# A change to a kernel

A Trainium2 kernel in Tile. Each change is traced through the code before it is run; then its result is given, and at the end why.

## The inputs

From the reference program:

~~~python
D_MODEL = 1024
BATCH = 1
SEQ = 1024
DEPTH = 1
CHUNK = 64
Q_BLOCK = 128
PLE_DIM = 256
ROPE_THETA = 10000.0
DA_HEADS = 4
DA_QK_DIM = 64
DA_V_DIM = 128
DA_QK_W = DA_HEADS * 2 * DA_QK_DIM
DA_V_W = DA_HEADS * DA_V_DIM
ML_HEADS = 4
ML_DIM = 128
ML_W = ML_HEADS * ML_DIM
ML_CONV = 4
D_FF = 2816
FF_CONV = 3
EPS = 1e-6
IN_SIZES = (DA_QK_W, DA_QK_W, DA_V_W, 2 * ML_W, ML_W, ML_W, 2 * ML_HEADS, D_MODEL, D_MODEL)
N_IN = DA_QK_W * 2 + DA_V_W + 2 * ML_W + ML_W + ML_W + 2 * ML_HEADS + 2 * D_MODEL
kernel_name = "diffattn_mlstm_gated_hybrid_block"
_first_inputs = setup_inputs
_narrow_inputs = setup_inputs
~~~

The reference program's inputs, by name, type and shape:

~~~text
x: float32 [1, 1024, 1024]
p: float32 [1, 1, 1024, 256]
norm1_g: float32 [1, 1024]
w_in: float32 [1, 1024, 5640]
b_if: float32 [1, 8]
conv_m_w: float32 [1, 4, 1024]
lam_q1: float32 [1, 64]
lam_k1: float32 [1, 64]
lam_q2: float32 [1, 64]
lam_k2: float32 [1, 64]
da_norm_g: float32 [1, 128]
ml_norm_g: float32 [1, 128]
w_ya: float32 [1, 512, 1024]
w_yb: float32 [1, 512, 1024]
w_o: float32 [1, 1024, 1024]
norm2_g: float32 [1, 1024]
w_up: float32 [1, 1024, 5632]
conv_f_w: float32 [1, 3, 2816]
conv_f_b: float32 [1, 2816]
w_down: float32 [1, 2816, 1024]
w_ple: float32 [1, 256, 1024]
w_pg: float32 [1, 1024, 1024]
final_g: float32 [1024]
~~~

## The kernel

This version passes the check below. Parts that the changes do not touch are left out, as marked.

~~~python
import itertools
import math
from contextlib import ExitStack
import numpy as np
import concourse.bass as bass
import concourse.tile as tile
from concourse import mybir
from concourse._compat import with_exitstack
F32 = mybir.dt.float32
F32R = mybir.dt.float32r
AF = mybir.ActivationFunctionType
ALU = mybir.AluOpType
AX = mybir.AxisListType
PSUM = bass.MemoryType.PSUM
DRAM = bass.MemoryType.DRAM
P = 128
D = 1024
S = 1024
HALF = 512
KD = D // P
NTB = S // P
H = 4
CHUNK = 64
PLE = 256
D_FF = 2816
NFF = D_FF // P
PLE_TOK = 384
PLE_CHUNKS = ((640, 1024), (256, 640), (0, 256))
FF_GROUPS = (4, 4, 3)
# ... lines 30 to 36 stand in the diff
LATE_O = True
LATE_D = True
WARM = 12
HI_ACT = (1, 3, 5)
SS_CUT = 6
LO_M = "DDDDDDD"
LO_O = "DDDDDDD"
LO_UP = "DDDDDDD"
LO_DOWN = "DDDDDDD"
EPS = 1e-6
LAM_INIT = 0.8 - 0.6 * math.exp(-0.3 * 0)
NEG = -3.0e38
MASKED = -1.0e30
T_Q, T_K, T_VA, T_QM, T_KM, T_VM, T_OM, T_GA, T_GB = 0, 4, 8, 12, 16, 20, 24, 28, 36
_VEC_COLS = {}
_vec_n = 0
for _name, _w in (
    ("g1", KD), ("g2", KD), ("gf", KD),
# ... lines 55 to 61 left out
def block_kernel(ctx: ExitStack, tc: tile.TileContext, a: dict, out: bass.AP):
    nc = tc.nc
    PE, ACT, DVE, POOL, SP = nc.tensor, nc.scalar, nc.vector, nc.gpsimd, nc.sync
    cst = ctx.enter_context(tc.tile_pool(name="cst", bufs=1))
    wp = ctx.enter_context(tc.tile_pool(name="wp", bufs=3))
    xp = ctx.enter_context(tc.tile_pool(name="xp", bufs=16))
    ps_ctx = ExitStack()
    pools = {}
    def psum_phase(tag, **bufs):
        ps_ctx.close()
        pools.clear()
        for kind, n in bufs.items():
            pools[kind] = ps_ctx.enter_context(tc.tile_pool(name=f"ps_{kind}_{tag}", bufs=n, space=PSUM))
    psum_phase("a", big=2, acc=2, mid=2)
    drp = ctx.enter_context(tc.tile_pool(name="drp", bufs=1, space=DRAM))
    vec = cst.tile([P, N_VEC], F32, tag="vec", name="vec")
    SP.dma_start(out=vec, in_=a["vecs"])
    ident = cst.tile([P, P], F32, tag="ident", name="ident")
    ones = cst.tile([P, P], F32, tag="ones", name="ones")
    DVE.memset(ones, 1.0)
    mhalf = cst.tile([P, NTB], F32, tag="mhalf", name="mhalf")
    DVE.memset(mhalf, -0.5)
    def v(name, i=0, n=1):
        lo = _VEC_COLS[name][0] + i
        return vec[:, lo:lo + n]
    def acc(name):
        return pools["acc"].tile([P, HALF], F32, tag="acc", name=name)
    def mid(name):
        if "mid" not in pools:
            return acc(name)
        return pools["mid"].tile([P, HALF], F32, tag="mid", name=name)
    def big(name):
        return pools["big"].tile([P, S], F32, tag="big", name=name)
# ... lines 95 to 97 left out
    def split(hi, lo, src, scale=None, lo_eng=None):
        if scale is None:
            ACT.activation(out=hi, in_=src, func=AF.Copy)
            (lo_eng or DVE).tensor_tensor(out=lo, in0=src, in1=hi.bitcast(F32), op=ALU.subtract)
        else:
            ACT.activation(out=hi, in_=src, func=AF.Copy, scale=scale)
            DVE.scalar_tensor_tensor(
                out=lo, in0=src, scalar=scale, in1=hi.bitcast(F32), op0=ALU.mult, op1=ALU.subtract)
    def load_w(dram, k0, k1, lo_eng=None):
        pieces = []
        for k in range(k0, k1, 4):
            n = min(4, k1 - k)
            wf = wp.tile([P, 4, P], F32, tag="wf", name="wf")[:, :n]
            wh = wp.tile([P, 4, P], F32R, tag="wh", name="wh")[:, :n]
            wl = wp.tile([P, 4, P], F32R, tag="wl", name="wl")[:, :n]
            SP.dma_start(out=wf, in_=dram[:, k:k + n, :])
            split(wh, wl, wf, lo_eng=lo_eng)
            pieces += [(wh[:, i], wl[:, i]) for i in range(n)]
        return pieces
    def cut(rhs, c):
        return [(xh[:, c], xl[:, c]) for xh, xl in rhs]
    def gemm_part(w, rhs, ps, first=True, last=True):
        n = len(w)
        for k in range(n):
            wh, wl = w[k]
            xh, xl = rhs[k]
            PE.matmul(ps, wh, xh, start=(first and k == 0), stop=False)
            PE.matmul(ps, wh, xl, start=False, stop=False)
            PE.matmul(ps, wl, xh, start=False, stop=(last and k == n - 1))
        return ps
    def gemm(w, rhs, name, evict, wide=False):
        pw = big(name) if wide else None
        for half in range(2):
            c = half_slice(half)
            evict(half, c, gemm_part(w, cut(rhs, c), pw[:, c] if wide else acc(name)))
    def rms_cols(ss, dst, tbs, name):
        pcol = mid(f"pcol_{name}")
        n = len(tbs)
        for i, tb in enumerate(tbs):
            for q, part in enumerate(ss):
                PE.matmul(pcol[:, i:i + 1], part[:, i * P:(i + 1) * P], ones[:, 0:1], start=(q == 0), stop=(q == len(ss) - 1))
        ms = cst.tile([P, NTB], F32, tag="rms_ms", name="ms")
        DVE.tensor_scalar(out=ms[:, :n], in0=pcol[:, :n], scalar1=1.0 / D, scalar2=EPS, op0=ALU.mult, op1=ALU.add)
        POOL.tensor_tensor(out=dst[:, tbs[0]:tbs[0] + n], in0=ms[:, :n], in1=mhalf[:, :n], op=ALU.pow)
    def rms_diag(cols, tbs, pbc):
        for i, tb in enumerate(tbs):
            dg = cst.tile([P, P], F32, tag="rms_dg", name="dg", bufs=2)
            DVE.tensor_scalar(out=dg, in0=ident, scalar1=cols[:, tb:tb + 1], scalar2=None, op0=ALU.mult)
            PE.matmul(pbc[:, i * P:(i + 1) * P], ones, dg, start=True, stop=True)
    def rms_bcast(cols, tbs, dst, name):
        for q in range(0, len(tbs), 4):
            pbc = mid(f"pbc_{name}")
            rms_diag(cols, tbs[q:q + 4], pbc)
            n = len(tbs[q:q + 4])
            ACT.activation(out=dst[:, q * P:(q + n) * P], in_=pbc[:, :n * P], func=AF.Copy)
# ... lines 153 to 158 stand in the diff
    first = {T_Q: [], T_K: []}
    xg = []
    with tc.tile_pool(name="ld", bufs=3) as ld:
        ss = [ld.tile([P, S], F32, tag=f"ss{q}", name="ss1", bufs=1) for q in range(2)]
        for k in range(KD):
            xt = ld.tile([P, S], F32, tag="xt", name="xt", bufs=6)
            SP.dma_start(out=xt, in_=a["xT"][k * P:(k + 1) * P, :])
            for t, k0 in {0: ((T_Q, 0), (T_K, 0)), 1: ((T_Q, 4),), 2: ((T_K, 4),)}.get(k, ()):
# ... lines 167 to 172 stand in the diff
                ACT.activation(out=hi, in_=xt, func=AF.Copy, scale=v("g1", k))
            else:
                DVE.tensor_scalar(out=hi, in0=xt, scalar1=v("g1", k), scalar2=None, op0=ALU.mult)
            DVE.scalar_tensor_tensor(out=lo, in0=xt, scalar=v("g1", k), in1=hi.bitcast(F32),
                                     op0=ALU.mult, op1=ALU.subtract)
            if k in (0, SS_CUT):
                ACT.activation(out=ss[k > 0], in_=xt, func=AF.Square)
            else:
                sq = ld.tile([P, S], F32, tag="sq", name="sq")
                ACT.activation(out=sq, in_=xt, func=AF.Square)
                part = ss[k > SS_CUT]
                DVE.tensor_tensor(out=part, in0=part, in1=sq, op=ALU.add)
            xg.append((hi, lo))
        ahead = {}
        for t in (T_Q, T_K):
            pw = big("ps_k") if t == T_K else None
            ahead[t] = [gemm_part(first[t], cut(xg, half_slice(half)),
                                  pw[:, half_slice(half)] if pw is not None else acc("ps_q"))
# ... lines 191 to 197 stand in the diff
            z_w[t] = load_w(a["w_in"][t], 0, KD)
    def z_tile(t, name, evict):
        if t in ahead:
            for half, ps in enumerate(ahead.pop(t)):
                evict(half, half_slice(half), ps)
            return
# ... lines 204 to 237 stand in the diff
    HS, XS, ES = "h", "X", "e"
    slot_pools = {XS: xp}
    def tt(eng, out, in0, in1, op):
        eng.tensor_tensor(out=out, in0=in0, in1=in1, op=op)
    def copy(out, ps):
        ACT.activation(out=out, in_=ps, func=AF.Copy)
    def slot_tile(tag, shape, name):
        return slot_pools[tag].tile(shape, F32R, tag=tag, name=name)
    def combo(tag, name):
        t = slot_tile(tag, [P, S], name)
        return t[:, H0], t[:, H1]
    def new_blocks(n=KD // 2):
        return {m: [None] * n for m in BLOCKS}
    def put(blocks, name, i, src, tag, lo_eng):
        blocks[name][i] = combo(tag, name)
        split(*blocks[name][i], src, lo_eng=lo_eng)
    def w_split(src, lo_eng):
        n = src.shape[1]
        wh = wp.tile([P, 4, P], F32R, tag="wh", name="wh")[:, :n]
        wl = wp.tile([P, 4, P], F32R, tag="wl", name="wl")[:, :n]
        split(wh, wl, src, lo_eng=lo_eng)
        return [(wh[:, k], wl[:, k]) for k in range(n)]
    def ws(n, name):
        return wp.tile([P, 4, P], F32, tag="wf", name=name)[:, :n]
    def left_operands(jobs):
        for src1, src2, n, engs, order in jobs:
            if src2 is None:
                for blk in order:
                    yield load_pre((src1, blk), n)
                continue
            def load(src):
                t = wr.tile([P, 4, P], F32, tag="wr", name="wr")[:, :n]
                SP.dma_start(out=t, in_=src)
# ... lines 271 to 276 left out
            for blk in order:
# ... lines 278 to 286 left out
                yield w_split(src, POOL if engs[BLOCKS_BY_USE.index(blk)] == "P" else DVE)
    left, w_queue = [], []
    def next_w():
        while len(w_queue) < 3:
            w_queue.append(next(left[0], None))
        return w_queue.pop(0)
    def start_products(jobs):
        left[:] = [left_operands(jobs)]
        w_queue[:] = [next(left[0]) for _ in range(2)]
    def products(blocks, order=BLOCKS_BY_USE):
        bank = {b: acc(b) for b in ("b2", "b3", "b4")}
        for blk in order:
# ... lines 299 to 302 left out
            for k in range(n):
                (wh, wl), (xh, xl) = w[k], rhs[k]
                PE.matmul(bank[b], wh, xh, start=(k == 0 and not more), stop=False, **kw)
                PE.matmul(bank[b], wh, xl, start=False, stop=False, **kw)
                PE.matmul(bank[b], wl, xh, start=False, stop=(k == n - 1), **kw)
            yield blk, bank[b]
    def normed_blocks(blocks, src, gain, norm=True):
        hs = []
        for i in range(KD):
            hs.append(xp.tile([P, S], F32, tag=XS, name="hs"))
            if src is None:
                SP.dma_start(out=hs[i], in_=a["xT"][i * P:(i + 1) * P, :])
        def normed(i, c):
            if not norm:
                if c == H0:
                    ACT.activation(out=hs[i][:, c], in_=src[i][:, c], func=AF.Copy, scale=v(gain, i))
# ... lines 319 to 321 left out
            DVE.scalar_tensor_tensor(out=hs[i][:, c], in0=(src or hs)[i][:, c], scalar=v(gain, i), in1=rstd[:, c],
# ... lines 323 to 343 left out
        def step_5():
            t4 = []
            for i in range(4):
                t4.append(wp.tile([P, HALF], F32, tag="wf", name="t4"))
# ... lines 348 to 357 left out
    def mlstm_gates(at):
        small = at.tile([P, HALF], F32, tag="sw", name="gsmall", bufs=1)
        wgf = small[:, 0:64].rearrange("p (k g) -> p k g", k=KD)
        SP.dma_start(out=wgf, in_=a["w_g"])
        wg = at.tile([P, S], F32R, tag="e", name="wg", bufs=4)
        POOL.memset(wg.bitcast(F32), 0.0)
        wg = wg.rearrange("p (k c) -> p k c", k=KD)
        split(wg[:, :, 0:8], wg[:, :, 8:16], wgf)
        g16 = at.tile([16, S], F32, tag="raw", name="g16", bufs=2)
        for half in range(2):
            c = half_slice(half)
            pgt = acc("pg")
            for k in range(KD):
                PE.matmul(pgt, wg[:, k, :], xg[k][0][:, c], start=(k == 0), stop=False)
                PE.matmul(pgt, wg[:, k, :], xg[k][1][:, c], start=False, stop=(k == KD - 1))
            ACT.activation(out=g16[:, c], in_=pgt[0:16, :], func=AF.Copy)
        pg = mid("pgT")
        for tb in range(NTB):
            PE.transpose(pg[:, tb * 16:(tb + 1) * 16], g16[:, tb * P:(tb + 1) * P], ident[0:16, 0:16])
        gl = small[:, 64:128].rearrange("p (t g) -> p t g", t=NTB)
        gc = small[:, 128:192].rearrange("p (g t) -> p g t", g=8)
        pgv = pg[:, :NTB * 16].rearrange("p (t g) -> p t g", t=NTB)
        ACT.activation(out=gl, in_=pgv[:, :, 8:16], func=AF.Copy)
        DVE.tensor_tensor(out=gl, in0=pgv[:, :, 0:8], in1=gl, op=ALU.add)
        DVE.tensor_tensor(
            out=gc, in0=gl.rearrange("p t g -> p g t"),
            in1=rcol.unsqueeze(1).to_broadcast([P, 8, NTB]), op=ALU.mult)
        rows_t = at.tile([32, S], F32, tag="raw", name="rows", bufs=2)
        rows = [rows_t[:, i * P:(i + 1) * P] for i in range(6)]
        gcf = small[:, 128:192]
        pr = mid("pr")
        PE.transpose(pr[0:32, 0:P], gcf[:, 0:32], ident)
        PE.transpose(pr[0:32, P:2 * P], gcf[:, 32:64], ident)
        ig, fx = rows[0], rows[1]
        DVE.tensor_scalar(out=ig, in0=pr[0:32, 0:P], scalar1=v("bi")[0:32], scalar2=None, op0=ALU.add)
        DVE.tensor_scalar(out=fx, in0=pr[0:32, P:2 * P], scalar1=v("bf")[0:32], scalar2=None, op0=ALU.add)
        y, z, z2, pz = rows[2:6]
        DVE.scalar_tensor_tensor(out=y, in0=fx, scalar=-1.0, in1=fx, op0=ALU.mult, op1=ALU.max)
        ACT.activation(out=y, in_=y, func=AF.Exp, scale=-1.0)
        DVE.tensor_scalar(out=z, in0=y, scalar1=2.0, scalar2=None, op0=ALU.add)
        DVE.reciprocal(out=z, in_=z)
        DVE.tensor_tensor(out=z, in0=z, in1=y, op=ALU.mult)
        DVE.tensor_tensor(out=z2, in0=z, in1=z, op=ALU.mult)
        DVE.tensor_scalar(out=pz, in0=z2, scalar1=1.0 / 15.0, scalar2=None, op0=ALU.mult)
        for d in (13, 11, 9, 7, 5, 3):
            DVE.scalar_tensor_tensor(out=pz, in0=pz, scalar=1.0 / d, in1=z2, op0=ALU.add, op1=ALU.mult)
        DVE.scalar_tensor_tensor(out=pz, in0=pz, scalar=1.0, in1=z, op0=ALU.add, op1=ALU.mult)
        DVE.tensor_scalar(out=fx, in0=fx, scalar1=0.0, scalar2=None, op0=ALU.min)
        DVE.scalar_tensor_tensor(out=fx, in0=pz, scalar=-2.0, in1=fx, op0=ALU.mult, op1=ALU.add)
        b, u, ml = rows[2], rows[0], rows[3]
        DVE.tensor_tensor_scan(out=b, data0=ones[0:32, :], data1=fx, initial=0.0, op0=ALU.mult, op1=ALU.add)
        DVE.tensor_tensor(out=u, in0=ig, in1=b, op=ALU.subtract)
        DVE.tensor_tensor_scan(out=ml, data0=u, data1=u, initial=NEG, op0=ALU.max, op1=ALU.max)
        pl = mid("pl")
        PE.transpose(pl[0:1, 0:32], ml[:, P - 1:P], ident[0:32, 0:32])
        PE.transpose(pl[0:1, 32:64], b[:, P - 1:P], ident[0:32, 0:32])
        el = small[0:1, 192:256]
        DVE.tensor_copy(out=el, in_=pl[0:1, 0:64])
        mp = rows_t[0:1, 6 * P:6 * P + 32]
        DVE.memset(mp, 0.0)
        for h in range(H):
            DVE.tensor_tensor_scan(
                out=mp[:, h * 8 + 1:h * 8 + 8], data0=el[:, h * 8:h * 8 + 7],
                data1=el[:, 32 + h * 8:32 + h * 8 + 7], initial=0.0, op0=ALU.max, op1=ALU.add)
        pc = mid("pc")
        PE.matmul(pc[0:32, 0:1], mp, ones[0:1, 0:1], start=True, stop=True)
        mpc = at.tile([32, 1], F32, tag="cc", name="mpc", bufs=3)
        DVE.tensor_copy(out=mpc, in_=pc[0:32, 0:1])
        nm_, bm, wi, em, wk = rows[4], rows[5], rows[1], rows[5], rows[2]
        DVE.tensor_scalar(out=nm_, in0=ml, scalar1=mpc, scalar2=-1.0, op0=ALU.max, op1=ALU.mult)
        DVE.tensor_tensor(out=bm, in0=b, in1=nm_, op=ALU.subtract)
        ACT.activation(out=wi, in_=nm_, func=AF.Exp, bias=mpc)
        ACT.activation(out=em, in_=bm, func=AF.Exp, scale=-1.0)
        ACT.activation(out=wk, in_=u, func=AF.Exp, bias=nm_[:, P - 1:P])
        SP.dma_start(out=bc_d[0], in_=nm_)
        SP.dma_start(out=bc_d[1], in_=wi)
        pt = mid("pt")
# ... lines 435 to 449 stand in the diff
        dram_tiles(*d) for d in (("ao", H), ("hm", H - 1), ("ya", KD), ("ga", KD), ("gb", KD)))
    def load_split_to(hi, lo, src, lo_eng):
        for c in (H0, H1):
            raw = lo[:, c].bitcast(F32)
            SP.dma_start(out=raw, in_=src[:, c])
            split(hi[:, c], lo[:, c], raw, lo_eng=lo_eng)
        return hi, lo
    ao_hl = []
    def ao_load(h, halves=(0, 1)):
        ao_hl.append([qk_tile(n) for n in ("hi", "lo")])
        for half in halves:
            c = half_slice(half)
            SP.dma_start(out=ao_hl[h][1][:, c].bitcast(F32), in_=ao_d[h][:, c])
    def ao_split(h, half):
        hi, lo = (t[:, half_slice(half)] for t in ao_hl[h])
        split(hi, lo, lo.bitcast(F32))
    pre_d = {}
    def load_pre(key, n):
        wh, wl = (wp.tile([P, 4, P], F32R, tag=t, name=t)[:, :n] for t in ("wh", "wl"))
        for q, t in enumerate((wh, wl)):
            SP.dma_start(out=t.bitcast(F32), in_=pre_d[key][:, q, :n])
        return [(wh[:, k], wl[:, k]) for k in range(n)]
    with tc.tile_pool(name="att", bufs=1) as at:
        sc_ = at.tile([P, 256], F32, tag="raw", name="lamv", bufs=2)
        SP.dma_start(out=sc_, in_=a["lam"].partition_broadcast(P))
        tab_c = at.tile([P, S], F32, tag="tabc", name="tab_c")
        tab_s = at.tile([P, S], F32, tag="tabs", name="tab_s")
        SP.dma_start(out=tab_c, in_=a["rope_c"])
        SP.dma_start(out=tab_s, in_=a["rope_s"])
        lp = at.tile([P, 2, 64], F32, tag="oh", name="lp", bufs=2)
        lr = at.tile([P, 2], F32, tag="lr", name="lr")
        lv = sc_.rearrange("p (m two d) -> p m two d", m=2, two=2)
        DVE.tensor_tensor(out=lp, in0=lv[:, :, 0, :], in1=lv[:, :, 1, :], op=ALU.mult)
        DVE.tensor_reduce(out=lr, in_=lp, axis=AX.X, op=ALU.add)
        ACT.activation(out=lr, in_=lr, func=AF.Exp)
        neglam = at.tile([P, 1], F32, tag="neglam", name="neglam")
        DVE.tensor_tensor(out=neglam, in0=lr[:, 1:2], in1=lr[:, 0:1], op=ALU.subtract)
        DVE.tensor_scalar(out=neglam, in0=neglam, scalar1=-LAM_INIT, scalar2=None, op0=ALU.add)
        def raw_tile(name="raw"):
            return at.tile([P, S], F32, tag="raw", name=name, bufs=2)
        UP, DN = slice(0, 64), slice(64, 128)
        def rope_evict(scale, split_parts):
            raw = raw_tile()
            def evict(half, c, ps):
                sw = at.tile([P, HALF], F32, tag="sw", name="sw", bufs=1)
                r = raw[:, c]
                DVE.scalar_tensor_tensor(out=r, in0=ps, scalar=scale, in1=rstd[:, c], op0=ALU.mult, op1=ALU.mult)
                for g in range(4):
                    o = g ^ 1
                    SP.dma_start(out=sw[g * 32:(g + 1) * 32, :], in_=raw[o * 32:(o + 1) * 32, c])
                DVE.tensor_tensor(out=r, in0=r, in1=tab_c[:, c], op=ALU.mult)
                DVE.tensor_tensor(out=sw, in0=sw, in1=tab_s[:, c], op=ALU.mult)
                DVE.tensor_tensor(out=r, in0=r, in1=sw, op=ALU.add)
                split_parts(raw, c)
            return evict
        qs, ks, vas = {}, {}, {}
        def make_q(h):
            qh, ql = qs[h] = qk_tile("qh"), qk_tile("ql")
            def parts(rt, c):
                split(qh[:, c], ql[:, c], rt[:, c])
            yield from z_tile(T_Q + h, "ps_q", rope_evict(0.125, parts))
        def make_k(h):
            kh, kl = ks[h] = qk_tile("kh"), qk_tile("kl")
# ... lines 513 to 526 stand in the diff
            def raw_of(src):
                t = tile_of()[:, :src.shape[1]]
                SP.dma_start(out=t, in_=src)
                return t
            def put_ahead(key, t):
                n = t.shape[1]
                hi = tile_of(F32R)[:, :n]
                split(hi, t.bitcast(F32R), t)
                pre_d[key] = drp.tile([P, 2, n, P], F32, tag="pre" + "_".join(map(str, key)), name="pre")
                for q, part in enumerate((hi.bitcast(F32), t)):
                    SP.dma_start(out=pre_d[key][:, q], in_=part)
            for name, n in (("w_ya", 4), ("w_yb", 4), ("w_ple", 2)):
                for j in range(KD):
                    put_ahead((name, j), raw_of(a[name][j][:, :n]))
                    yield
            for name, u1, u2 in (("w_up", a["w_up"][0], a["w_up"][NFF]),
                                 ("w_down", a["w_down"][0], a["w_down"][KD // 2])):
                A11, A12, A21, A22 = u1[:, :4], u1[:, 4:8], u2[:, :4], u2[:, 4:8]
                for blk, srcs in (("B11", (A11,)), ("T1", (A21, A22)), ("T2", (A21, A22, A11)), ("B21", (A12,)),
                                  ("T3", (A21, A11)), ("B22", (A21, A22, A11, A12)), ("T4", (A22,))):
                    t = raw_of(srcs[0])
                    for i, src in enumerate(srcs[1:]):
# ... lines 549 to 557 left out
                    yield
        def norm_tail(h, oh, s2, half):
# ... lines 560 to 563 left out
            po = mid("po")
            for i in range(4):
                PE.transpose(po[:, i * P:(i + 1) * P], oh[:, i, :], ident)
            if (h, half) == (H - 1, 1):
                hi, lo = (t[:, H1] for t in ao_hl[h])
                split(hi, lo, po, scale=v("gda"))
                return
            o = oh.rearrange("p a b -> p (a b)")
            ACT.activation(out=o, in_=po, func=AF.Copy, scale=v("gda"))
            SP.dma_start(out=ao_d[h][:, half_slice(half)], in_=o)
        tails = []
        acc4 = []
        if True:
            def weights(h, qb):
# ... lines 578 to 580 left out
                rs = at.tile([P, 2], F32, tag="rsum", name="rsum", bufs=3)
                nm = at.tile([P, 2], F32, tag="nmax", name="nmax", bufs=3)
                def scores(o, n0, n1):
                    terms = (qh, kh), (qh, kl), (ql, kh)
                    for i, (q_, k_) in enumerate(terms):
                        for m, r in enumerate((UP, DN)):
                            PE.matmul(o[m], q_[r, qc], k_[r, n0:n1], start=(i == 0), stop=(i == len(terms) - 1))
                def expo(m, e, s_):
                    ACT.activation(out=e, in_=s_, func=AF.Exp, bias=nm[:, m:m + 1], scale=1.0,
                                   accum_out=rs[:, m:m + 1])
                if nk <= HALF:
                    ps = big("ps_s").rearrange("p (m k) -> p m k", m=2)
# ... lines 593 to 595 left out
                    et = at.tile([P, S], F32, tag="e", name="e", bufs=4)
# ... lines 597 to 599 left out
                else:
                    pss, es = [big("ps_s") for _ in range(2)], []
# ... lines 602 to 604 left out
                    for m, ps in enumerate(pss):
                        DVE.memset(ps[0:CHUNK, nk - CHUNK:nk], NEG)
                        DVE.tensor_reduce(out=nm[:, m:m + 1], in_=ps[:, :nk], axis=AX.X, op=ALU.max, negate=True)
                        et = at.tile([P, S], F32, tag="e", name="e", bufs=4)
                        expo(m, et[:, :nk], ps[:, :nk])
                        es.append(et[:, :nk])
                return es, rs
            def transposed(es, rs, qb):
                rr = at.tile([P, 2], F32, tag="rr", name="rr", bufs=3)
                DVE.reciprocal(out=rr, in_=rs)
                cc = at.tile([P, 1], F32, tag="cc", name="cc", bufs=3)
# ... lines 616 to 618 left out
                wT = at.tile([P, S], F32, tag="wT", name="wT", bufs=2)
                for j0 in range(0, qb + 1, 4):
                    j1 = min(qb + 1, j0 + 4)
                    pt = mid("pt")
                    for j in range(j0, j1):
                        PE.transpose(pt[:, (j - j0) * P:(j - j0 + 1) * P], es[0][:, j * P:(j + 1) * P], ident)
                    ACT.activation(out=wT[:, j0 * P:j1 * P], in_=pt[:, :(j1 - j0) * P], func=AF.Copy)
                return es, rr, wT
            def values(h, qb, es, rr, wT):
                va = vas[h]
                pav = mid("pav")
                for j in range(qb + 1):
                    PE.matmul(pav[:, :P], wT[:, j * P:(j + 1) * P], va[:, j, :], start=(j == 0), stop=(j == qb))
                i = qb % 4
                if i == 0:
                    acc4[:] = [at.tile([P, 4, P], F32, tag="oh", name="oh", bufs=2),
                               at.tile([P, 4], F32, tag="s2", name="s2", bufs=2)]
                oh, s2 = acc4
                DVE.tensor_scalar(out=oh[:, i, :], in0=pav[:, :P], scalar1=rr[:, 0:1], scalar2=None, op0=ALU.mult)
                ACT.activation(out=es[0][:, 0:P], in_=oh[:, i, :], func=AF.Square, accum_out=s2[:, i:i + 1])
                if i == 3:
                    tails.append((h, oh, s2, qb // 4))
                if tails and i == 1:
                    norm_tail(*tails.pop())
# ... lines 643 to 653 stand in the diff
        for (h, qb), nxt in zip(blocks, blocks[1:] + [None]):
            if qb == 0:
                if h == H - 1:
                    mlstm_gates(at)
            if w is None:
# ... lines 659 to 669 stand in the diff
                    ao_load(qb)
                elif qb < 6:
                    ao_split(qb // 2 - 1, qb % 2)
            w = w_next
        ao_load(H - 2)
        ao_load(H - 1, (0,))
        for _ in ahead_steps:
            pass
        pull(steps, 4)
        norm_tail(*tails.pop())
        for _ in steps:
# ... lines 681 to 686 stand in the diff
    zb = new_blocks()
    with tc.tile_pool(name="yp", bufs=4) as yp:
        def y_a(js, bank):
            ws = [load_pre(("w_ya", j), 4) for j in js]
            ps = [[bank("ps_ya") for _ in range(2)] for _ in js]
            for h in range(H):
                for w, banks in zip(ws, ps):
                    for half, ps_ in enumerate(banks):
                        gemm_part(w[h:h + 1], cut(ao_hl[h:h + 1], half_slice(half)), ps_, first=h == 0, last=h == H - 1)
            for j, banks in zip(js, ps):
                for half, ps_ in enumerate(banks):
                    t = yp.tile([P, HALF], F32, tag="yo", name="ya")
                    copy(t, ps_)
                    SP.dma_start(out=ya_d[j][:, half_slice(half)], in_=t)
        steps = normed_blocks(zb, None, "g1")
        y_a((0, 1), acc)
        steps[0]()
        steps[1]()
        for j in range(2, KD):
            y_a((j,), mid if j % 4 > 1 else acc)
            if j in (2, 3):
                steps[j]()
        steps[4]()
    aop_ctx.close()
    GATE_PAIRS = [(T_GA + 4, T_GA + 5), (T_GA + 6, T_GA + 7)] + [(T_GB + j, T_GB + j + 1) for j in range(0, KD, 2)]
    pair_jobs = [(T_QM, T_KM), GATE_PAIRS[0]]
    for h in range(H):
        pair_jobs.append((T_OM + h, T_GA + h))
        if h + 1 < H:
            pair_jobs.append((T_QM + h + 1, T_KM + h + 1))
        pair_jobs += GATE_PAIRS[h + 1:h + 2] if h + 1 < H else GATE_PAIRS[h + 1:]
    start_products([(a["w_in"][t1], a["w_in"][t2], 4, LO_M, BLOCKS_BY_USE) for t1, t2 in pair_jobs])
    hm_hl = [], []
    merged = new_blocks()
    mw_ctx = ExitStack()
    mw = mw_ctx.enter_context(tc.tile_pool(name="mw", bufs=4))
    mask = mw.tile([P, P], F32, tag="mask", name="mask", bufs=1)
    SP.dma_start(out=mask, in_=a["mask"])
    def work(name, w=S, dtype=F32):
        return mw.tile([P, w], dtype, tag="m", name=name)
    def s_tile(tag, bufs=1):
# ... lines 728 to 730 left out
        for blk, ps in products(blocks):
# ... lines 732 to 739 left out
    def make_qk(h):
        cvs = [mw.tile([P, S], F32, tag="cv", name="cv", bufs=3) for _ in range(2)]
# ... lines 742 to 770 left out
    def gate_out(t, half, val):
        c = half_slice(half)
        if t < T_GB:
            y = s_tile("sg", 2)
            SP.dma_start(out=y, in_=ya_d[t - T_GA][:, c])
            tt(DVE, val, val, y, ALU.mult)
        SP.dma_start(out=(ga_d[t - T_GA] if t < T_GB else gb_d[t - T_GB])[:, c], in_=val)
    def gate_pair(t1, t2, om=None):
        def ready(row, half, t):
            if row == 0 and om is not None:
# ... lines 781 to 786 left out
    def mlstm_head(h):
        v1 = v1s[h]
# ... lines 789 to 791 left out
        SP.dma_start(out=wb, in_=bc_d[1, g, :].rearrange("c t -> (c t)").partition_broadcast(P))
        dec = mw.tile([P, NTB], F32, tag="dec", name="dec", bufs=2)
        DVE.tensor_copy(out=dec, in_=wb.rearrange("p (c t) -> p c t", c=NTB)[:, :, P - 1])
        DVE.tensor_tensor(out=wb, in0=wb, in1=qT, op=ALU.mult)
        xb = work("xb")
        SP.dma_start(out=xb, in_=bc_d[0, g, :].rearrange("c t -> (c t)").partition_broadcast(P))
        xv = xb.rearrange("p (c t) -> p c t", c=NTB)
        DVE.tensor_tensor(out=xv, in0=xv, in1=mask.unsqueeze(1).to_broadcast([P, NTB, P]), op=ALU.add)
        for c in range(NTB):
            ACT.activation(out=xv[:, c, :], in_=xv[:, c, :], func=AF.Exp, bias=mg[:, 0, h * 8 + c:h * 8 + c + 1])
        kw = work("kw")
        for half in range(2):
            hs = half_slice(half)
            pS, pk = acc("pS"), acc("pk")
            for c in range(4):
                cs, cg = slice(c * P, (c + 1) * P), slice((4 * half + c) * P, (4 * half + c + 1) * P)
                PE.matmul(pS[:, cs], kT[:, cg], qT[:, cg], start=True, stop=True)
                PE.transpose(pk[:, cs], kT[:, cg], ident)
# ... lines 810 to 813 left out
        num = work("num", NTB * (P + 1)).rearrange("p (c e) -> p c e", c=NTB)
        C = None
        for c in range(NTB):
            cs = slice(c * P, (c + 1) * P)
            pn = mid("pn")
            PE.matmul(pn[:, :P + 1], xb[:, cs], v1[:, c, :], start=True, stop=(c == 0))
            if c:
                PE.matmul(pn[:, :P + 1], wb[:, cs], C, start=False, stop=True)
            ACT.activation(out=num[:, c, :], in_=pn[:, :P + 1], func=AF.Copy)
            if c < NTB - 1:
                pc = mid("pc")
                PE.matmul(pc[:, :P + 1], kw[:, cs], v1[:, c, :], start=True, stop=True)
# ... lines 826 to 832 left out
        def col(name):
            return mw.tile([P, NTB], F32, tag=name, name=name, bufs=2)
        rd, mu, var = col("rd"), col("mu"), col("var")
        DVE.scalar_tensor_tensor(out=rd, in0=num[:, :, P], scalar=-1.0, in1=num[:, :, P], op0=ALU.mult, op1=ALU.max)
        DVE.tensor_tensor(out=rd, in0=rd, in1=mg[:, 2, g], op=ALU.max)
        DVE.reciprocal(out=rd, in_=rd)
        DVE.tensor_reduce(out=mu, in_=num[:, :, 0:P], axis=AX.X, op=ALU.add)
        DVE.tensor_scalar(out=mu, in0=mu, scalar1=-1.0 / P, scalar2=None, op0=ALU.mult)
        DVE.tensor_tensor(out=num[:, :, 0:P], in0=num[:, :, 0:P],
                          in1=mu.unsqueeze(2).to_broadcast([P, NTB, P]), op=ALU.add)
        DVE.tensor_tensor(out=num[:, :, 0:P], in0=num[:, :, 0:P],
                           in1=rd.unsqueeze(2).to_broadcast([P, NTB, P]), op=ALU.mult)
        for c in range(NTB):
            ACT.activation(out=xb[:, c * P:(c + 1) * P], in_=num[:, c, 0:P], func=AF.Square, accum_out=var[:, c:c + 1])
        DVE.tensor_scalar(out=var, in0=var, scalar1=1.0 / P, scalar2=EPS, op0=ALU.mult, op1=ALU.add)
        POOL.tensor_tensor(out=var, in0=var, in1=mhalf, op=ALU.pow)
        DVE.tensor_tensor(out=num[:, :, 0:P], in0=num[:, :, 0:P],
                           in1=var.unsqueeze(2).to_broadcast([P, NTB, P]), op=ALU.mult)
        return num
    def mlstm_out(h, num):
        om = vmp.tile([P, NTB, P + 1], F32, tag="vm", name="om").rearrange("p a b -> p (a b)")[:, 0:S]
        gate_pair(T_OM + h, T_GA + h, om)
        for half in range(2):
            pt = mid("pt")
            for i in range(4):
                PE.transpose(pt[:, i * P:(i + 1) * P], num[:, half * 4 + i, 0:P], ident)
            c = half_slice(half)
            DVE.scalar_tensor_tensor(out=om[:, c], in0=pt, scalar=v("gml"), in1=om[:, c], op0=ALU.mult, op1=ALU.mult)
            if h < H - 1:
                SP.dma_start(out=hm_d[h][:, c], in_=om[:, c])
# ... lines 863 to 865 left out
    for h in range(H):
        num = mlstm_head(h)
        om = mlstm_out(h, num)
        if h + 1 < H:
            qks.append(make_qk(h + 1))
            gate_pair(*GATE_PAIRS[h + 1])
    for h in range(H - 1):
        hi = mw.tile([P, S], F32R, tag="cv", name="hmh", bufs=3)
        lo = vmp.tile([P, NTB, P + 1], F32R, tag="vm", name="hml").rearrange("p a b -> p (a b)")[:, 0:S]
        load_split_to(hi, lo, hm_d[h], DVE)
        for c, parts in zip((H0, H1), hm_hl):
            parts.append((hi[:, c], lo[:, c]))
    lo = work("hml", dtype=F32R)
    for c, parts in zip((H0, H1), hm_hl):
        hi = mw.tile([P, HALF], F32R, tag="sg", name="hmh", bufs=2)
        split(hi, lo[:, c], om[:, c], lo_eng=DVE)
        parts.append((hi, lo[:, c]))
    for pair in GATE_PAIRS[H:]:
        gate_pair(*pair)
# ... lines 885 to 887 left out
    def lo_eng(k):
        return POOL if (LO_YB, LO_YB_LAST)[n >= KD - 2][k] == "P" else DVE
    for n, j in enumerate(OUT_ORDER):
        i = j % 4
        m = work("mg")
        SP.dma_start(out=m, in_=gb_d[j])
        gs = [s_tile(t) for t in (("s1", "u2") if n % 2 == 0 else ("s5", "c"))]
        for half in range(2):
            SP.dma_start(out=gs[half], in_=ga_d[j][:, half_slice(half)])
# ... lines 897 to 899 left out
        def evict(half, c, ps):
            tt(DVE, m[:, c], ps, m[:, c], ALU.mult)
            tt(DVE, m[:, c], gs[half], m[:, c], ALU.add)
            if n % 2 == 0 and half == 0:
                put(merged, "B11", i, k1[:, H0], next(slots), lo_eng(0))
            elif n % 2 == 0:
                tt(DVE, k1[:, H0], k1[:, H1], k1[:, H0], ALU.subtract)
                put(merged, "T1", i, k1[:, H0], next(slots), lo_eng(1))
            elif half == 1:
                tt(DVE, k1[:, H0], k2[:, H1], k1[:, H0], ALU.subtract)
                put(merged, "T2", i, k1[:, H0], next(slots), lo_eng(2))
                tt(DVE, k1[:, H1], k2[:, H1], k1[:, H1], ALU.subtract)
                put(merged, "T3", i, k1[:, H1], next(slots), lo_eng(3))
                put(merged, "B22", i, k2[:, H1], next(slots), lo_eng(4))
                if last:
                    tt(DVE, k1[:, H0], k2[:, H0], k1[:, H0], ALU.subtract)
                    put(merged, "T4", i, k1[:, H0], next(slots), lo_eng(6))
            else:
                put(merged, "B21", i, k2[:, H0], next(slots), lo_eng(5))
                if not last:
                    tt(DVE, k1[:, H0], k2[:, H0], k1[:, H0], ALU.subtract)
                    put(merged, "T4", i, k1[:, H0], next(slots), lo_eng(6))
        last = LATE_O and n == KD - 1
        w = load_pre(("w_yb", j), 4)
        if n == KD - 1:
            start_products([(a["w_o"][j], a["w_o"][j + 4], 4, LO_O, o_order(j)) for j in range(KD // 2)])
        for half in (1, 0) if n % 2 and not last else (0, 1):
            evict(half, half_slice(half), gemm_part(w, hm_hl[half], acc("ps_yb")))
    mw_ctx.close()
    vmp_ctx.close()
    xr = ctx.enter_context(tc.tile_pool(name="xr", bufs=6))
    xr0 = ctx.enter_context(tc.tile_pool(name="xr0", bufs=2, side="right"))
    x1 = [None] * KD
    ff_ctx = ExitStack()
    ff = ff_ctx.enter_context(tc.tile_pool(name="ff", bufs=2, side="right"))
    ss2 = ff.tile([P, S], F32, tag="ac", name="ss2", bufs=3)
    def half_of(tag, bufs=2, dtype=F32):
# ... lines 937 to 943 left out
    for j in range(KD // 2):
        for q in (j, j + 4):
            x1[q] = (xr if j else xr0).tile([P, S], F32, tag="x1", name="x1")
            SP.dma_start(out=x1[q], in_=a["xT"][q * P:(q + 1) * P, :])
        for blk, ps in products(merged, o_order(j)):
# ... lines 949 to 959 left out
        if j == 1:
            tags = (("s1", 1), ("u2", 1)), (("s5", 2), ("s5", 2))
            for k in range(PLE // P):
                ph.append([])
                for half in range(2):
                    if k == 0:
                        hi, lo = (half_of(*t, dtype=F32R) for t in tags[half])
                    else:
                        t = ff.tile([P, S], F32R, tag="ac", name="ph", bufs=3)
                        hi, lo = t[:, H0], t[:, H1]
                    t = wp.tile([P, HALF], F32, tag="wf", name="pf")
                    SP.dma_start(out=t, in_=a["pT"][k * P:(k + 1) * P, half_slice(half)])
                    split(hi, lo, t)
                    ph[k].append((hi, lo))
    pd = [drp.tile([P, S], F32, tag=f"pd{j}", name=f"pd{j}") for j in range(PLE_EARLY)]
# ... lines 975 to 979 left out
    for n, f0 in zip(FF_GROUPS, f0s):
        jobs += [(a["w_down"][j][:, f0:f0 + 2 * n, :], a["w_down"][j + KD // 2][:, f0:f0 + 2 * n, :], n, LO_DOWN, down_order(j, f0))
                 if j or f0 else ("w_down", None, n, LO_DOWN, down_order(j, f0)) for j in range(KD // 2)]
    def ple_early(j):
# ... lines 984 to 986 left out
        for half in range(2):
            ps = gemm_part(w, [p[half] for p in ph], acc("ps_p"))
            t = wr.tile([P, HALF], F32, tag="wr", name="pp")
            copy(t, ps)
            SP.dma_start(out=pd[j][:, half_slice(half)], in_=t)
            yield
    gd = [{m: drp.tile([P, HALF], F32, tag=f"gd{i}{m}", name=f"gd{i}{m}") for m in BLOCKS} for i in range(NFF // 2)]
    def up_pair(t, ff, rest, after):
        ac = ff.tile([P, S], F32, tag="ac", name="ac", bufs=3)
        ar0 = ff.tile([P, 2 + HALF], F32, tag="ar", name="ar0")
        ar1 = ff.tile([P, 2 + HALF], F32, tag="ar", name="ar1")
        def conv(half, ar):
            o = ac[:, half_slice(half)]
            ACT.activation(out=o, in_=ar[:, 2:], func=AF.Identity, scale=v("cf", t * 3 + 2), bias=v("cb", t))
# ... lines 1001 to 1006 left out
        for blk, ps in products(hb):
# ... lines 1008 to 1011 left out
            elif blk == "T2":
                copy(u2, ps)
                while rest:
                    rest.pop()()
            elif blk == "B21":
                tt(DVE, ar0[:, 2:], ps, s1, ALU.add)
                tt(DVE, ar0[:, 2:], ar0[:, 2:], rstd[:, H0], ALU.mult)
            elif blk == "T3":
                tt(DVE, s5, ps, s5, ALU.add)
            elif blk == "B22":
                tt(DVE, ar1[:, 2:], ps, u2, ALU.add)
                tt(DVE, ar1[:, 2:], ar1[:, 2:], rstd[:, H1], ALU.mult)
# ... lines 1024 to 1026 left out
        def finish(part=None):
# ... lines 1028 to 1034 left out
            tt(DVE, ac, ac, rstd, ALU.mult)
            g = gd[t // 2]
            def store(m, src):
                SP.dma_start(out=g[m], in_=src)
            if t % 2 == 0:
# ... lines 1040 to 1042 left out
                even.append(ac)
            else:
                p = even.pop()
# ... lines 1046 to 1053 left out
        rest.append(finish)
# ... lines 1055 to 1058 left out
    def build(gi, m):
        for k in range(FF_GROUPS[gi]):
            hi, lo = gblocks[gi][m][k] = combo(group_slots[gi].pop(0), m)
            raw = lo.bitcast(F32)
            SP.dma_start(out=raw, in_=gd[f0s[gi] // 2 + k][m])
            split(hi, lo, raw, lo_eng=DVE)
    even, rest = [], []
    early = itertools.chain(*(ple_early(j) for j in range(PLE_EARLY)))
    hb = new_blocks()
    steps = normed_blocks(hb, x1, "g2", norm=False)
    next(early)
    steps[0]()
    rms_cols([ss2], rcol, ALL_TB, "n2")
    steps[1]()
    for _ in range(2):
        next(early)
    rms_bcast(rcol, ALL_TB, rstd, "n2")
    steps[2]()
    for _ in early:
        pass
    for t in range(NFF):
        if t == 0:
            up_pair(t, ff, rest, lambda m: dict(zip(("B11", "T1"), steps[3:])).get(m, lambda: None)())
# ... lines 1082 to 1086 left out
    x2 = [None] * KD
    def split_x2(j, half):
        c = half_slice(half)
        if x2[j] is None:
            x2[j] = [slot_tile(x2_slots.pop(0), [P, S], "x2") for _ in range(2)]
# ... lines 1092 to 1095 left out
        for blk, ps in products(gblocks[gi], down_order(j, f0s[gi])):
# ... lines 1097 to 1111 left out
    with tc.tile_pool(name="fin", bufs=2) as fp:
        def load_wpg(j):
            hi, lo = (slot_tile(wpg_slots.pop(0), [P, KD, P], "wpg") for _ in range(2))
            for k in range(0, KD, 4):
                wf = wp.tile([P, 4, P], F32, tag="wf", name="wf")
# ... lines 1117 to 1161 left out
        for _ in pending:
# ... lines 1163 to 1175 left out
def _layout(inp):
    f = {k: np.asarray(x) for k, x in inp.items()}
    w_in = f["w_in"][0]
# ... lines 1179 to 1184 left out
    def put(name, arr):
        lo, hi = _VEC_COLS[name]
# ... lines 1187 to 1207 left out
        "w_in": _tiles(w_main),
# ... lines 1209 to 1231 left out
~~~

## The check

Each version is built for the chip and then run in the instruction-level simulator with its race detector on. The run must end, and the outputs must be finite and agree with the reference within bounds. A version can fail by a data race, a semaphore race, a deadlock, NaN or inf, wrong values, a read of memory that it has not written, or a refusal by the build. The simulator fills memory that was never written with NaN and refuses most reads of bytes that still belong to an earlier tile. Tile gives a tile its slot at its first write; tiles of one tag take their slots in the order in which the code first writes them, while other ready work may be reordered; a deadlock over slots is found when the kernel is built.

## Change 1, to the kernel above

~~~diff
--- before.py
+++ after.py
@@ -30,7 +30,7 @@
 PLE_EARLY = 8
 OUT_ORDER = (0, 4, 1, 5, 2, 6, 3, 7)
 Z_STEP = 2
-PULLS = (1, 2, 0)
+PULLS = ((2, 2, 0), (1, 2, 0), (1, 2, 0), (1, 1, 0))
 PULL_START = 2
 LO_YB = "DDDDDDD"
 LO_YB_LAST = "DDDDDDD"
@@ -153,6 +153,47 @@
     ALL_TB = list(range(NTB))
     rstd = cst.tile([P, S], F32, tag="rstd", name="rstd1")
     rcol = cst.tile([P, NTB], F32, tag="rcol", name="rcol")
+    vmp_ctx = ExitStack()
+    vmp = vmp_ctx.enter_context(tc.tile_pool(name="vmp", bufs=4, side="right"))
+    v1s = []
+    aop_ctx = ExitStack()
+    NQK = 8
+    qkp = aop_ctx.enter_context(tc.tile_pool(name="qkp", bufs=NQK, side="right"))
+    def qk_tile(name):
+        return qkp.tile([P, S], F32R, tag="qk", name=name)
+    vw_ctx = ExitStack()
+    vwp = vw_ctx.enter_context(tc.tile_pool(name="vwp", bufs=4, side="right"))
+    v_w = {}
+    def v_load(t):
+        v_w[t] = []
+        for k in (0, 4):
+            hi, lo = (vwp.tile([P, 4, 2, P], F32R, tag="vw", name=n) for n in ("vwh", "vwl"))
+            for i in range(2):
+                SP.dma_start(out=lo[:, :, i].bitcast(F32), in_=a["w_in"][t + i][:, k:k + 4, :])
+            v_w[t].append((hi, lo))
+    def v_split(t):
+        for hi, lo in v_w[t]:
+            split(hi, lo, lo.bitcast(F32))
+    def v_pair(t, name, outs, wide=False):
+        w = v_w.pop(t)
+        for tb in range(NTB):
+            if not wide:
+                ps = acc(name)[:, 0:2 * P]
+            else:
+                if tb % 4 == 0:
+                    pw = big(name)
+                ps = pw[:, tb % 4 * 2 * P:(tb % 4 + 1) * 2 * P]
+            for k in range(KD):
+                hi, lo = (q[:, k % 4].rearrange("p a b -> p (a b)") for q in w[k // 4])
+                xh, xl = (q[:, tb * P:(tb + 1) * P] for q in xg[k])
+                PE.matmul(ps, xh, hi, start=(k == 0), stop=False)
+                PE.matmul(ps, xh, lo, start=False, stop=False)
+                PE.matmul(ps, xl, hi, start=False, stop=(k == KD - 1))
+                if k == 3:
+                    yield
+            for i, out_ in enumerate(outs(tb)):
+                ACT.activation(out=out_, in_=ps[:, i * P:(i + 1) * P], func=AF.Copy, scale=rcol[:, tb:tb + 1])
+            yield
     warm = mid("warm")
     for _ in range(WARM):
         PE.matmul(warm[:, :P], ones, ones, start=True, stop=True)
@@ -167,6 +208,8 @@
                 first[t] += load_w(a["w_in"][t], k0, k0 + 4, lo_eng=DVE)
             if k == 3:
                 SP.dma_start(out=ident, in_=a["ident"])
+            if k == 6:
+                v_load(T_VA)
             hi = xp.tile([P, S], F32R, tag="X", name="xh")
             lo = xp.tile([P, S], F32R, tag="X", name="xl")
             if k in HI_ACT:
@@ -191,7 +234,8 @@
                         for half in range(2)]
         rms_cols(ss, rcol, ALL_TB, "n1")
         rms_bcast(rcol, ALL_TB, rstd, "n1")
-    z_order = [T_VA] + [t + h for h in range(1, H) for t in (T_Q, T_K, T_VA)] + [T_VM + h for h in range(H)]
+    v_split(T_VA)
+    z_order = [t + h for h in range(1, H) for t in (T_Q, T_K)]
     z_w = {}
     def load_z(t):
         if t in z_order and t not in z_w:
@@ -204,34 +248,17 @@
         load_z(t)
         w = z_w.pop(t)
         z_order.remove(t)
-        wide = big(name) if t == T_VA else None
         for half in range(2):
             if half and z_order:
                 load_z(z_order[0])
             c = half_slice(half)
-            ps = acc(name) if wide is None else wide[:, c]
+            ps = acc(name)
             for k in range(0, KD, Z_STEP):
                 last = k + Z_STEP == KD
                 gemm_part(w[k:k + Z_STEP], cut(xg[k:k + Z_STEP], c), ps, first=k == 0, last=last)
                 if last:
                     evict(half, c, ps)
                 yield
-    def tok_tile(t, tmp, tk, name):
-        later = []
-        def evict(half, c, ps):
-            fm = tmp()
-            DVE.tensor_tensor(out=fm[:, c], in0=ps, in1=rstd[:, c], op=ALU.mult)
-            later.append((half, fm))
-        for _ in z_tile(t, f"ps_{name}", evict):
-            yield
-            while later:
-                half, fm = later.pop()
-                pt = mid("pt")
-                for i in range(4):
-                    PE.transpose(pt[:, i * P:(i + 1) * P], fm[:, (half * 4 + i) * P:(half * 4 + i + 1) * P], ident)
-                ACT.activation(
-                    out=tk[:, half * 4:half * 4 + 4, 0:P],
-                    in_=pt.rearrange("p (a b) -> p a b", a=4), func=AF.Copy)
     BLOCKS_BY_USE = ("B11", "T1", "T2", "B21", "T3", "B22", "T4")
     BLOCKS_BY_BUILD = ("B11", "T1", "B21", "T2", "B22", "T3", "T4")
     BLOCKS = ("B11", "T1", "T2", "B21", "T3", "B22", "T4")
@@ -435,15 +462,7 @@
         for i, r in enumerate((u, wk, em)):
             PE.transpose(pt[:, i * 32:(i + 1) * 32], r, ident[0:32, 0:32])
         ACT.activation(out=mg.rearrange("p a b -> p (a b)"), in_=pt[:, 0:96], func=AF.Copy)
-    vmp_ctx = ExitStack()
-    vmp = vmp_ctx.enter_context(tc.tile_pool(name="vmp", bufs=4, side="right"))
-    v1s = []
-    aop_ctx = ExitStack()
-    NQK = 8
-    qkp = aop_ctx.enter_context(tc.tile_pool(name="qkp", bufs=NQK, side="right"))
-    def qk_tile(name):
-        return qkp.tile([P, S], F32R, tag="qk", name=name)
-    PRE = 4
+    PRE = 2
     def dram_tiles(name, n):
         return [drp.tile([P, S], F32, tag=f"{name}{j}", name=f"{name}{j}") for j in range(n)]
     ao_d, hm_d, ya_d, ga_d, gb_d = (
@@ -513,14 +532,23 @@
             def parts(rt, c):
                 split(kh[:, c], kl[:, c], rt[:, c])
             yield from z_tile(T_K + h, "ps_k", rope_evict(1.0, parts))
-        def make_va(h):
-            vas[h] = at.tile([P, NTB, P], F32, tag="va", name="va", bufs=4)
-            yield from tok_tile(T_VA + h, raw_tile, vas[h], "va")
+        def make_va(h, wide=False):
+            for i in range(2):
+                vas[h + i] = at.tile([P, NTB, P], F32, tag="va", name="va", bufs=4)
+            yield from v_pair(T_VA + h, "ps_va", lambda tb: [vas[h + i][:, tb, :] for i in range(2)], wide)
         def make_v1(h):
-            v1 = vmp.tile([P, NTB, P + 1], F32, tag="vm", name="v1")
-            v1s.append(v1)
-            yield from tok_tile(T_VM + h, raw_tile, v1, "v1")
-            DVE.memset(v1[:, :, P:P + 1], 1.0)
+            for _ in range(2):
+                v1s.append(vmp.tile([P, NTB, P + 1], F32, tag="vm", name="v1"))
+            pair = v1s[h:h + 2]
+            yield from v_pair(T_VM + h, "ps_v1", lambda tb: [v1[:, tb, 0:P] for v1 in pair])
+            for v1 in pair:
+                DVE.memset(v1[:, :, P:P + 1], 1.0)
+        def with_v(steps, at_, t):
+            v_load(t)
+            for i, _ in enumerate(steps):
+                if i == at_:
+                    v_split(t)
+                yield
         def split_ahead():
             def tile_of(dt=F32):
                 return at.tile([P, 4, P], dt, tag="pr", name="pr", bufs=PRE)
@@ -643,11 +671,14 @@
         def pull(steps, n=1):
             for _ in range(n):
                 next(steps, None)
-        for steps in (make_q(0), make_k(0), make_va(0)):
+        load_z(z_order[0])
+        for steps in (make_q(0), make_k(0), make_va(0, True)):
             for _ in steps:
                 pass
+        v1_first = make_v1(0)
         steps = itertools.chain(
-            *(make(h) for h in range(1, H) for make in (make_q, make_k, make_va)), *(make_v1(h) for h in range(H)))
+            with_v(make_q(1), 3, T_VA + 2), make_va(2), with_v(make_k(1), 3, T_VM),
+            make_q(2), make_k(2), v1_first, with_v(make_q(3), 3, T_VM + 2), make_k(3), make_v1(2))
         blocks = [(h, qb) for h in range(H) for qb in range(NTB)]
         w = None
         ahead_steps = split_ahead()
@@ -659,11 +690,11 @@
                 pull(steps, PULL_START)
                 w = weights(h, qb)
             w_next = weights(*nxt) if nxt else None
-            pull(steps, PULLS[0])
+            pull(steps, PULLS[h][0])
             t = transposed(*w, qb)
-            pull(steps, PULLS[1])
+            pull(steps, PULLS[h][1])
             values(h, qb, *t)
-            pull(steps, PULLS[2])
+            pull(steps, PULLS[h][2])
             pull(ahead_steps, 1 + (qb % 4 == 3))
             if h == H - 1:
                 if qb < 2:
@@ -681,6 +712,7 @@
             pass
         for h, half in ((H - 2, 0), (H - 2, 1), (H - 1, 0)):
             ao_split(h, half)
+    vw_ctx.close()
     psum_phase("m", acc=4, mid=4)
     hp = slot_pools[HS] = ctx.enter_context(tc.tile_pool(name="hp", bufs=12))
     wr = ctx.enter_context(tc.tile_pool(name="wr", bufs=5))
~~~

### Trace

1. Hunks in order.
 - `PULLS` becomes one triple per head.
 - `vmp`, `qkp` and a new `vwp` (4 bufs, tag `vw`, tiles `[P, 4, 2, P]` F32R) open on the right side before `ld`. `v_load`, `v_split` and `v_pair` are new.
 - `v_load(T_VA)` is issued at k == 6 of the x loop.
 - `z_order` keeps only q and k of heads 1 to 3, and `tok_tile` with its transposes goes.
 - `PRE` drops from 4 to 2 (tag `pr`).
 - `make_va` and `make_v1` work on head pairs, and `with_v` is new.
 - `load_z` is called before head 0, and the step chain is reordered.
 - Pulls use `PULLS[h]`. `vw_ctx.close()` follows the `at` block.

2. Are the `vw` slots enough? One `v_load` makes two (hi, lo) pairs, four tiles for four slots. `lo` is first written by DMA and `hi` by `v_split`. The next `v_load` (T_VA+2) runs at the first pull of `steps`, after `make_va(0, True)` has been run out. T_VM is loaded after `make_va(2)`, and T_VM+2 after `v1_first`. Each new load only waits for matmuls already written, so no slot cycle forms.

3. Does each split come before its use? `with_v` splits at i == 3. `z_tile` yields 4 times per half, 8 in all, so i == 3 occurs for q1, k1 and q3. T_VM is split inside k1, and q2 and k2 follow before `v1_first`. `v_w.pop(t)` finds its key every time. `split(hi, lo, lo.bitcast(F32))` writes `hi` on ACT, then `lo = lo - hi` elementwise in place, with Tile tracking the dependence.

4. Operands of `v_pair`: `xh` is `[128, 128]` F32R as stationary operand and `hi[:, k % 4]` flattens to `[128, 256]` as moving operand. The output is `[128 tokens, 256]` F32, 1 KiB, inside one bank. Eight k × 3 matmuls share one start and one stop. ACT then scales by `rcol[:, tb:tb + 1]`, the per-token factor, which is right because tokens are now the partitions. The old path multiplied by `rstd` and transposed, which gives the same value.

5. Wide form: tb 0 to 3 take columns 0, 256, 512 and 768 of one `big` tile, two groups per bank. The second group's start clears the bank's written bits, as the Trainium skill's PSUM page describes, but not the data. The first group has already stopped, and no generator interleaves there. Its values survive. PSUM pools remain 4 + 2 + 2 banks.

6. Pull counts: is any head's data late? Two starting pulls and 4 per block give 30 before block (0,7), where `weights(1, 0)` is written. q1 takes 8, va 16, k1 8; at 30, k1 has made six yields and half 0 was evicted at its fourth. `weights(1, 0)` needs keys 0 to 127 only. Head 0 ends at 34. Before (1,7) the count is 34 + 21 = 55, past k2's end at 48. Before (2,7) it is 58 + 21 = 79; k3 spans 73 to 80, so half 0 is present and half 1 arrives in that block. `make_v1(2)` ends at 96 of 98. Values of head 1 use `vas[1]` from the first pair; head 2 uses the second. Names and data are in time.

7. `raw` and `qk` slots: `mlstm_gates` needs both `raw` slots at (3,0), and k3's last use of `raw` is at pull 80, within block (2,7). q2's first eviction is pull 36, after block (0,7). q3's is pull 68, when head 1 is finished. Both sets find released slots.

8. `load_z(z_order[0])` early puts two pieces of T_Q+1 into `wh`/`wl` (3 slots). The `ahead` products have been written by then and nothing else takes those tags before q1. It closes.

9. Pool order: right side is `vmp`, `qkp`, `vwp`; `vwp` closes first, `qkp` at `aop_ctx.close()`, `vmp` later. Last opened is first closed.

10. Space, in bytes per partition, while `ld` is open. `xp` 65,536, `wp` 9 × 2,048 = 18,432, `ld` (2 + 6 + 3) × 4,096 = 45,056. Right side: `vmp` 4 × 4,128 = 16,512, `qkp` 32,768, `vwp` 4 × 4,096 = 16,384, together 65,664. The sum is 194,688 plus about 7 KB of `cst`. That is below 212,992 (208 KiB).

11. Space while `at` is open. `at`: `raw` 8,192, `tabc` and `tabs` 8,192, `oh` 4,096, `sw` 2,048, `e` 16,384, `wT` 8,192, `va` 4 × 4,096 = 16,384, `pr` 2 × 2,048 = 4,096. That makes 67,584. With `xp` 65,536, `wp` 18,432 and the right side 65,664 the sum is 217,216. `cst` adds at least `rstd` 4,096, `ident` and `ones` 1,024 and `rms_dg` 1,024, so 223,360 without `vec` or small columns.

12. Does this fit? The Trainium skill's SBUF page gives 224 KiB active less 16 KiB of DMA-descriptor scratch, about 208 KiB = 212,992 usable. The need exceeds it by more than 10,000 bytes. As a cross-check, the version before needs 16,384 less for `vwp` and 4,096 more for `pr`: 211,072 plus `vec` and small tiles, just under 212,992. That matches a kernel that builds against this limit.

13. Could something shrink? `va` has `bufs=4` in both versions, `NQK` is still 8, `xp` must hold all 16 x tiles for the whole phase, and `raw` keeps 2. The only reduction is `PRE`, 4,096 bytes against 16,384 added. `vwp` is open until after `at` closes. Left-out lines can only add tags. The remaining doubt is whether the scratch is really withheld: against the full 229,376 the sum would fit.

14. Weighing: order, slots, PSUM and arithmetic close. The fault met first is space: opening `at` beside `vwp` needs about 219 KiB where about 208 KiB are usable. It holds on every schedule and should surface at pool allocation. The forecast is that the build refuses the kernel for lack of SBUF.

Verdict before the run: the build refuses it (chance of passing: 27 in 100).

### Result

The version was refused by the build.

~~~text
ValueError: Not enough space for pool "att" with 66.5 kb per partition, max_allocated=0 in MemoryType.SB. There was 54.65625 kb per partition left
  Pool allocated at kernel.py:491
  line 1261, in kernel: block_kernel(tc, aps, out)
~~~

## Trying a fix

Steps 11 and 12 found this fault: the 66.5 kb of `att` is their 67,584 bytes plus 512 of small tiles. With 54.65625 kb left, 12,128 bytes are missing. The 16,384 of `vwp` set this off. A repair must free three 4,096-byte slots while head pairs stay.

~~~diff
--- before.py
+++ after.py
@@ -163,10 +163,10 @@
         return qkp.tile([P, S], F32R, tag="qk", name=name)
     vw_ctx = ExitStack()
-    vwp = vw_ctx.enter_context(tc.tile_pool(name="vwp", bufs=4, side="right"))
+    vwp = vw_ctx.enter_context(tc.tile_pool(name="vwp", bufs=2, side="right"))
     v_w = {}
-    def v_load(t):
+    def v_load(t, spare=(vmp, "vm", 4)):
         v_w[t] = []
-        for k in (0, 4):
-            hi, lo = (vwp.tile([P, 4, 2, P], F32R, tag="vw", name=n) for n in ("vwh", "vwl"))
+        for k, (pool, tag, bufs) in ((0, (vwp, "vw", 2)), (4, spare)):
+            hi, lo = (pool.tile([P, 4, 2, P], F32R, tag=tag, name=n, bufs=bufs) for n in ("vwh", "vwl"))
             for i in range(2):
                 SP.dma_start(out=lo[:, :, i].bitcast(F32), in_=a["w_in"][t + i][:, k:k + 4, :])
@@ -545,5 +545,5 @@
                 DVE.memset(v1[:, :, P:P + 1], 1.0)
         def with_v(steps, at_, t):
-            v_load(t)
+            v_load(t, (at, "va", 4) if t == T_VM + 2 else (vmp, "vm", 4))
             for i, _ in enumerate(steps):
                 if i == at_:
@@ -645,5 +645,5 @@
                                          op0=ALU.mult, op1=ALU.mult)
                 DVE.scalar_tensor_tensor(out=es[0], in0=es[1], scalar=cc, in1=es[0], op0=ALU.mult, op1=ALU.add)
-                wT = at.tile([P, S], F32, tag="wT", name="wT", bufs=2)
+                wT = at.tile([P, S], F32, tag="wT", name="wT", bufs=1)
                 for j0 in range(0, qb + 1, 4):
                     j1 = min(qb + 1, j0 + 4)
~~~

`vwp` gives back 8,192 bytes and `wT` 4,096, so `att` needs 62.5 kb of 62.65625. Weights for k 4 to 7 borrow `vm` slots before `v1` needs them; the last load, at pull 65, borrows `va` slots of heads 0 and 1, finished at 58. `values` reads each `wT` before the next is written. The margin is 160 bytes, and unrun faults such as `PRE = 2` may appear. Chance of passing: 72 in 100.

The patched version was refused by the build.

~~~text
DOES NOT COMPILE: [INTERNAL_ERROR] [NCC_INLA001] Unhandled exception with message: === BIR verification failed ===
Reason: Instruction output is consumed by FP32r matmult I-480 but is not rounded to FP32r
Instruction: I-192
Opcode: DMACopy
Instruction Source: (DMACopy: I-192)Source Kernel "kernel:"File "kernel.py",line 172
Output index: 0
Argument AP:
Access Pattern: [[1024,128],[256,4],[1,128]]
Offset: 0
Memory Location: {vwl_191}@SB<0,171872>(128x4096)#Internal DebugInfo: <vwl_191||[128, 4, 2, 128]>
[cut]
~~~

### A second try, on top of the first

The pool fault is gone; another that it hid now shows. Output 0 of I-192, the DMA at line 172, is an unrounded F32 write into `vwl_191`, consumed by FP32r matmul I-480. Its pattern `[256,4],[1,128]` is `lo[:, :, i]` of `v_load`, four runs of 128 at steps of 256. `v_split` then overwrites all 1,024 elements in place with one DVE write. In `load_split_to` and `ao_load` the DMA is also followed by an in-place write, and those passed before; the message is cut there. A repair must keep raw bytes out of tiles that these matmuls read. Loading into `wf` and splitting per `i`, as `load_w` does, leaves only rounded writers. All three `v_load` calls are cured together.

~~~diff
--- before.py
+++ after.py
@@ -170,9 +170,8 @@
             hi, lo = (pool.tile([P, 4, 2, P], F32R, tag=tag, name=n, bufs=bufs) for n in ("vwh", "vwl"))
             for i in range(2):
-                SP.dma_start(out=lo[:, :, i].bitcast(F32), in_=a["w_in"][t + i][:, k:k + 4, :])
+                wf = wp.tile([P, 4, P], F32, tag="wf", name="wf")
+                SP.dma_start(out=wf, in_=a["w_in"][t + i][:, k:k + 4, :])
+                split(hi[:, :, i], lo[:, :, i], wf)
             v_w[t].append((hi, lo))
-    def v_split(t):
-        for hi, lo in v_w[t]:
-            split(hi, lo, lo.bitcast(F32))
     def v_pair(t, name, outs, wide=False):
         w = v_w.pop(t)
@@ -235,5 +234,4 @@
         rms_cols(ss, rcol, ALL_TB, "n1")
         rms_bcast(rcol, ALL_TB, rstd, "n1")
-    v_split(T_VA)
     z_order = [t + h for h in range(1, H) for t in (T_Q, T_K)]
     z_w = {}
@@ -545,8 +543,7 @@
                 DVE.memset(v1[:, :, P:P + 1], 1.0)
         def with_v(steps, at_, t):
-            v_load(t, (at, "va", 4) if t == T_VM + 2 else (vmp, "vm", 4))
             for i, _ in enumerate(steps):
                 if i == at_:
-                    v_split(t)
+                    v_load(t, (at, "va", 4) if t == T_VM + 2 else (vmp, "vm", 4))
                 yield
         def split_ahead():
~~~

Only ACT and DVE now write `hi` and `lo`, both in F32R, so the DMA named in the message no longer feeds a matmul. `wf` has three slots, each free after its own split, and no pool grows. Loads move to i == 3, the last at pull 68, after head 1 and before `make_v1(2)`. Open risks are `PRE = 2` in the left-out lines, the borrowed slots, and verifier rules not yet reached. Chance of passing: 74 in 100.

The patched version passed the check.

The run confirms that the space fits and that rounded writers satisfy the verifier; nothing was run on a chip. Both faults are cured. Given up are the early DMA apart from its split, and the overlap of two `wT` tiles. "Must free three 4,096-byte slots" is too strict: any 12,128 bytes would do. "All three `v_load` calls" is false: two printed calls make four loads. "Loads move to i == 3" leaves out `v_load(T_VA)`, still at k == 6. "A repair must keep raw bytes out of tiles that these matmuls read" is too strict: `load_split_to` puts raw bytes into such a tile, splits them in place, and passed.

## Why change 1 failed

The trace and the first try had the space fault right. The rule, that all pools open together must fit side by side in a partition, comes from the first message; the Trainium skill's SBUF page gives the limit. Before the change no `vwp` was open beside `att`.

The second fault has its own rule, stated by the second message: the output of the DMA at line 172, consumed by an FP32r matmul, has to be rounded to FP32r. The change put raw F32 bytes into `lo` by DMA, in four separate runs, and relied on a later in-place subtraction to round them. Before the change `load_w` protected these weights: the DMA wrote a separate F32 tile `wf`, and `split` wrote `wh` and `wl` in F32R. The patch restores that form. The refused version also overwrote every raw byte with a rounded value before its matmuls, so the patch meets the verifier's rule and does not change the values that the matmuls read. Why the verifier accepts the in-place form of `load_split_to` and not this one is not shown here; no run tested it alone.

On a chip. The build refuses this version, so no program exists and nothing reaches a chip.

The trace in hindsight. Steps 11 and 12 decided the first refusal. `cst` holds 7,232 bytes, not only the 6,144 listed, and the true need is 224,960. The cross-check in step 12 then gives 212,672 for the earlier version, just below the limit.

The doubt in step 13, whether the scratch is really withheld, is settled by the refusal: with 229,376 available, `att` would have fitted unless `cst` were far larger than the printed tiles. Step 13 named `PRE` as the only reduction, which holds for the change as written. More could shrink than it considered: the patched version passes with one `wT` buffer and with half of the value weights in `vm` and `va` slots.

Step 3 judged the in-place split by order alone and left out the rounding rule, so step 14 closed the case with one fault where there were two. The patched version passed with `PRE = 2`, the head pairs, the new step chain and the new pull counts. The slot count of step 2 was not run as written, since the weights now take other slots.

To carry over. When a change opens a new pool that stays open across a large existing one, add up in bytes every pool live at that point, small padded columns included, and compare with the 208 KiB usable per partition. Set any buffer reduction in the same change against the growth. For each new FP32r matmul operand, also list every writer of its tile and ask whether it rounds to FP32r. For a DMA of unrounded F32 data, a separate F32 tile is the plain way.
